# A change to a kernel

A Trainium2 kernel in raw Bass. Each change is traced through the code before it is run; then its result is given, and at the end why.

## The inputs

From the reference program:

~~~python
D_MODEL = 1024
BATCH = 1
SEQ = 512
DEPTH = 1
DEC_BATCH = 8
DEC_SEQ = 1
PAST_LEN = 4096
PAGE_SIZE = 128
MIX = D_MODEL
RET_WIDTH = MIX // 2
RET_HEADS = 4
RET_DK = RET_WIDTH // RET_HEADS
RET_DV = RET_WIDTH // RET_HEADS
RET_CHUNK = 128
CONV_WIDTH = MIX - RET_WIDTH
CONV_K = 3
IN_COLS = 4 * RET_WIDTH + 3 * CONV_WIDTH
ROPE_BASE = 10000.0
PEER_HEADS = 8
PEER_NKEYS = 128
PEER_NEXPERTS = PEER_NKEYS * PEER_NKEYS
PEER_DKEY = 256
PEER_HALF = PEER_DKEY // 2
PEER_TOPK = 16
PEER_BLOCK = 128
N_MOD = 6
EPS = 1e-6
kernel_name = "hybrid_retention_shortconv_peer_step"
_drawn_inputs = setup_inputs
def setup_inputs(seed: int = 0) -> dict:
    key = jax.random.key(seed)
    ks = jax.random.split(key, 24)
    f32 = jnp.float32
    nrm = lambda k, shape, s: jax.random.normal(k, shape, f32) * s
    D = D_MODEL
    return {
        "x_prompt": nrm(ks[0], (BATCH, SEQ, D), 1.0),
        "x_sample": nrm(ks[1], (DEC_BATCH, DEC_SEQ, D), 1.0),
        "c_prompt": nrm(ks[2], (BATCH, D), 1.0),
        "c_sample": nrm(ks[3], (DEC_BATCH, D), 1.0),
        "state_ret": nrm(ks[4], (DEPTH, DEC_BATCH, RET_HEADS, RET_DK, RET_DV), 0.5),
        "cache_conv": nrm(ks[5], (DEPTH, DEC_BATCH, CONV_K - 1, CONV_WIDTH), 1.0),
        "w_ada": nrm(ks[6], (DEPTH, D, N_MOD * D), 0.5 * D ** -0.5),
        "b_ada": nrm(ks[7], (DEPTH, N_MOD * D), 0.01),
        "g_pre1": 1.0 + nrm(ks[8], (DEPTH, D), 0.05),
        "g_post1": 1.0 + nrm(ks[9], (DEPTH, D), 0.05),
        "g_pre2": 1.0 + nrm(ks[10], (DEPTH, D), 0.05),
        "g_post2": 1.0 + nrm(ks[11], (DEPTH, D), 0.05),
        "w_in": nrm(ks[12], (DEPTH, D, IN_COLS), D ** -0.5),
        "w_out": nrm(ks[13], (DEPTH, MIX, D), MIX ** -0.5),
        "conv_w": nrm(ks[14], (DEPTH, CONV_K, CONV_WIDTH), CONV_K ** -0.5),
        "conv_b": nrm(ks[15], (DEPTH, CONV_WIDTH), 0.01),
        "w_q": nrm(ks[16], (DEPTH, D, PEER_HEADS * PEER_DKEY), D ** -0.5),
        "sub_keys": nrm(ks[17], (DEPTH, PEER_HEADS, 2, PEER_NKEYS, PEER_HALF), PEER_HALF ** -0.5),
        "u_tab": nrm(ks[18], (DEPTH, PEER_NEXPERTS, D), D ** -0.5),
        "v_tab": nrm(ks[19], (DEPTH, PEER_NEXPERTS, D), PEER_HEADS ** -0.5),
    }
def setup_inputs(seed=0):
    import zlib
    import numpy as np
    out = dict(_drawn_inputs(seed))
    spreads = {}
    factors = {'g_post2': 3.875, 'conv_b': 3.468}
    for name, (base, spread) in spreads.items():
        noise = np.random.default_rng([zlib.crc32(name.encode()), seed]).standard_normal(out[name].shape)
        drawn = base * np.exp(spread * noise) if base else spread * noise
        out[name] = __import__('jax').numpy.asarray(drawn.astype(out[name].dtype))
    for name, factor in factors.items():
        out[name] = (out[name] * factor).astype(out[name].dtype)
    return out
~~~

## The kernel

This version passes the check below. Parts that the changes do not touch are left out, as marked.

~~~python
from contextlib import ExitStack
import numpy as np
import concourse.bass as bass
from concourse import mybir
F32 = mybir.dt.float32
F32R = mybir.dt.float32r
U32 = mybir.dt.uint32
ALU = mybir.AluOpType
ACT = mybir.ActivationFunctionType
AX = mybir.AxisListType
P = 128
D = 1024
KD = D // P
SEQ = 512
NS = 8
T = SEQ + NS
TH = T // 2
# ... lines 18 to 21 left out
EPS = 1e-6
# ... lines 23 to 25 left out
PH = 8
NK = 128
TOPK = 16
HK = PH * TOPK
TT = 112
TILES = -(-T // TT)
ND = (TILES - 1) * TT
TG = T - ND
# ... lines 34 to 52 left out
def build(nc, xT, cT, w_ada, b_ada, gains, w_in, w_out, w_q, keysT, utab, vtab, s0, conv_s, conv_w,
# ... lines 54 to 56 left out
    with outer:
        def sb(stack, name, shape, dt=F32, side="left"):
            return stack.enter_context(nc.sbuf_tensor(name, shape, dt, side=side))
        def sem(name):
            return outer.enter_context(nc.semaphore(name))
# ... lines 62 to 66 left out
        co = sb(outer, "co", [P, 4, KD, 1 + NS])
        tsm = sb(outer, "tsm", [P, KD, NS])
        rs = sb(outer, "rs", [P, T])
        ones, ident, iota = cst[:, 0, :], cst[:, 1, :], cst[:, 2, :]
        ps = outer.enter_context(nc.psum_tensor("ps", [P, 8, 512], F32))
        def pair(n):
            return ps[:, 2 * n:2 * n + 2, 0:TH]
        def halves(ap):
            return ap.rearrange("p (a b) -> p a b", a=2)
        def residual(note, await_step, m, slot, x_ok):
            rs_of_samples = rs[:, SEQ:T].unsqueeze(1).to_broadcast([P, KD, NS])
            await_step(note(nc.vector.tensor_tensor(tsm[:], m[:, :, SEQ:T], rs_of_samples, ALU.mult)))
            await_step(note(nc.vector.tensor_tensor(tsm[:], tsm[:], co[:, slot, :, 1:1 + NS], ALU.mult)))
            nc.vector.tensor_tensor(x[:, :, SEQ:T], x[:, :, SEQ:T], tsm[:], ALU.add)
            scaled = []
            for k in range(KD + 1):
                if k < KD:
                    scaled.append(note(nc.vector.tensor_tensor(m[:, k, 0:SEQ], m[:, k, 0:SEQ], rs[:, 0:SEQ],
                                                               ALU.mult)))
                if k:
                    await_step(scaled[k - 1])
                    nc.vector.scalar_tensor_tensor(
                        x[:, k - 1, 0:SEQ], m[:, k - 1, 0:SEQ], co[:, slot, k - 1, 0:1], x[:, k - 1, 0:SEQ],
                        ALU.mult, ALU.add).then_inc(x_ok, 1)
# ... lines 91 to 94 left out
        io = dict(xT=xT, cT=cT, b_ada=b_ada, gains=gains, keysT=keysT, utab=utab, vtab=vtab, s0=s0,
# ... lines 96 to 99 left out
        mixer_stage(nc, sem, sb, pair, halves, residual, on_chip, hh, hl, qp, io,
                    {ADA: w_ada, WIN: w_in, WOUT: w_out, WQ: w_q})
        io["ahead"] = ahead_dram
        peer_stage(nc, sem, sb, pair, halves, residual, on_chip, hh, hl, packed, qp, io)
def mixer_stage(nc, sem, sb, pair, halves, residual, on_chip, hh, hl, qp, io, w_dram):
    x, h, mod, cst, gain, co, tsm, rs, ps = on_chip
    ones, ident = cst[:, 0, :], cst[:, 1, :]
    stack = ExitStack()
    with stack:
# ... lines 109 to 128 left out
        both = sb(stack, "both", [2 * (1 + NS), 1 + NS])
# ... lines 130 to 205 left out
        for n, (kind, at) in enumerate(order):
# ... lines 207 to 229 left out
        with nc.Block() as block:
            @block.sync
            def _(sp):
                sp.dma_start(cs[:], io["cT"]).then_inc(in_c, 16)
                def load(n):
                    kind, at = order[n]
                    if n >= NSLOT:
                        last = n - NSLOT
                        if last in split:
                            sp.wait_ge(wl_ok, split.index(last) + 1)
                        else:
                            sp.wait_ge(mod_mm, rows_at[last] + 1)
                    sp.dma_start(wr[:, n % NSLOT], w_dram[kind][at]).then_inc(w_slot[n % NSLOT], 16)
                load(0)
                sp.dma_start(x[:], io["xT"]).then_inc(in_x, 16)
                sp.dma_start(cst[:], io["consts"]).then_inc(in_cst, 16)
                for n in range(1, NSLOT):
                    load(n)
                for dst, name in ((bad[:], "b_ada"), (gain[:], "gains"), (cw[:], "conv_w"),
                                  (exs[:, :, 0:CK - 1, :], "conv_s"), (kde[:], "kdecay")):
                    sp.dma_start(dst, io[name]).then_inc(in_misc, 16)
                for n in range(NSLOT, len(order)):
                    load(n)
                    c = n - OUT_AT
                    if c == 0:
                        sp.wait_ge(blank_ok, 1)
                    if 0 <= c < CLEARS:
# ... lines 257 to 259 left out
                        sp.dma_start(io["gates"][g:g + size, :, i * wide:(i + 1) * wide]
                                     .rearrange("g p c a t -> p g (c a t)"),
                                     blank[:].unsqueeze(1).to_broadcast([P, size, TT * GB // 2])).then_inc(io["cleared"], 16)
                    if n == ROWS_1 + 2:
                        sp.dma_start(tg[:], io["trig"]).then_inc(in_trig, 16)
                    if n == ROWS_1 + 6:
                        for hd in range(2):
                            sp.dma_start(dec[:, hd, :], io["decay"][hd]).then_inc(in_dec[hd], 16)
                        sp.dma_start(state, io["s0"]).then_inc(in_state, 16)
                    if n == ROWS_1 + 14:
                        sp.wait_ge(rot_mul, 2 * RH)
                        sp.dma_start(sel, io["starts"]).then_inc(in_sel, 16)
            @block.tensor
            def _(pe):
                done = [0]
# ... lines 275 to 467 left out
            def _(act):
# ... lines 469 to 478 left out
                def high(i):
# ... lines 480 to 483 left out
                    nc.scalar.activation(wh[:, i % 2], wr[:, n % NSLOT], ACT.Copy).then_inc(wh_ok, 1)
                def root(n):
                    act.wait_ge(ms_ok, n)
                    nc.scalar.activation(rs[:], rs[:], ACT.Sqrt).then_inc(rt_ok, 1)
                def high_h(n, shift):
                    base = (n - 1) * (1 + KD)
                    act.wait_ge(hk_ok, base + 1)
                    nc.scalar.activation(hh[:, :, SEQ:T], tsm[:], ACT.Copy).then_inc(hh_ok, 1)
# ... lines 492 to 498 left out
                nc.scalar.activation(cp[:, :, 0:1 + NS], cs[:], ACT.Copy).then_inc(chi_ok, 1)
                high(0)
                act.wait_ge(in_x, 16)
                nc.scalar.activation(mix[:], x[:], ACT.Square).then_inc(sq_ok, 1)
# ... lines 503 to 510 left out
                for i in range(N_IN):
                    if i + 1 < N_IN:
                        high(IN_AT + i + 1)
                    if i == V_AT + 1:
                        act.wait_ge(v_mm, 2)
                        nc.scalar.activation(vt[:], ps[:, 0:CHUNKS, :], ACT.Copy).then_inc(v_ok, 1)
                        nc.scalar.activation(vs[:], ps[:, CHUNKS, :], ACT.Copy).then_inc(v_ok, 1)
# ... lines 518 to 531 left out
                nc.scalar.activation(hh[:, RH:KD], mix[:, RH:KD], ACT.Copy).then_inc(hc_ok, 1)
                high(HEADS_AT + 1)
                act.wait_ge(in_misc, 16 * 5)
                for hd in range(RH):
# ... lines 536 to 538 left out
                    for c in range(CHUNKS):
                        nc.scalar.activation(kd[:, c, :], ps[:, 4, c * P:(c + 1) * P], ACT.Copy,
                                             scale=kde[:, hd, c:c + 1]).then_inc(kd_ok, 1)
# ... lines 542 to 545 left out
                    nc.scalar.activation(qk[:, 1, hd, 0:SEQ], ps[:, 5, :], ACT.Copy).then_inc(o_ok, 1)
                    act.wait_ge(st_mm, hd + 1)
                    nc.scalar.activation(so[:, hd, :], ps[:, 6, 0:P], ACT.Copy).then_inc(st_ok, 1)
# ... lines 549 to 553 left out
                nc.scalar.activation(qk[:, 1, :, SEQ:T], ps[:, 2, 0:RH * NS].rearrange("p (h b) -> p h b", h=RH),
                                     ACT.Copy).then_inc(o_ok, 1)
                def high_rows(hd):
                    act.wait_ge(ret_ok, hd + 1)
                    nc.scalar.activation(hh[:, hd], mix[:, hd], ACT.Copy).then_inc(hh_ok, 1)
                for hd in range(RH):
# ... lines 560 to 564 left out
                    nc.scalar.activation(t1, qk[:, 1, hd, :], ACT.Square).then_inc(oq_ok, 1)
                    act.wait_ge(ve_ok, hd + 1)
                    nc.scalar.activation(t2, t2, ACT.Sqrt).then_inc(sd_ok, 1)
# ... lines 568 to 573 left out
                for b in range(KD):
# ... lines 575 to 578 left out
                    nc.scalar.activation(halves(mix[:, b, :]), pair((M0 + b) % RING), ACT.Square).then_inc(m_ok, 1)
                root(2)
                copy_rows(2)
                for k in range(KD):
                    act.wait_ge(x1_ok, k + 1)
                    nc.scalar.activation(mix[:, k], x[:, k], ACT.Square).then_inc(sq_ok, 1)
# ... lines 585 to 590 left out
                for b in range(2 * PH):
# ... lines 592 to 594 left out
                    nc.scalar.activation(halves(qp[:, b, :]), pair((Q2 + b) % RING), ACT.Copy).then_inc(qp_ok, 1)
                act.wait_ge(qp_ok, 2 * PH)
            @block.gpsimd
            def _(pool):
                nc.gpsimd.memset(ext[:, :, 0:CK - 1], 0.0).then_inc(zero_ok, 1)
                nc.gpsimd.memset(blank[:], 0.0).then_inc(blank_ok, 1)
                for n in range(2 * RH):
                    pool.wait_ge(rot_mul, n + 1)
                    nc.gpsimd.tensor_tensor(qk[:, n // RH, n % RH, :], mix[:, n % 2, :], mix[:, 2 + n % 2, :],
                                            ALU.add).then_inc(rot_ok, 1)
# ... lines 605 to 610 left out
                pool.dma_start(io["conv_p"], ext[:, :, SEQ:SEQ + CK - 1]).then_inc(stored, 16)
                pool.dma_start(io["conv_so"], exs[:, :, 1:CK, :]).then_inc(stored, 16)
# ... lines 613 to 615 left out
                for hd in range(2, RH):
                    pool.wait_ge(pr_ok, CHUNKS * (hd - 1))
                    pool.dma_start(dec[:, hd % 2, :], io["decay"][hd]).then_inc(in_dec[hd], 16)
                pool.wait_ge(st_ok, RH)
                pool.dma_start(io["ret_p"], so[:]).then_inc(stored, 16)
                pool.wait_ge(sn_ok, NS)
                pool.dma_start(io["ret_s"], state).then_inc(stored, 16)
                pool.wait_ge(stored, 16 * 4)
            @block.vector
            def _(dve):
                done = [0]
# ... lines 627 to 630 left out
                def await_step(n):
                    dve.wait_ge(steps, n)
                def link(ins):
                    await_step(note(ins))
# ... lines 635 to 660 left out
                def modulated(n, slot, shift, first_high):
# ... lines 662 to 664 left out
                    nc.vector.tensor_tensor(tsm[:], tsm[:], mod[:, shift * KD:(shift + 1) * KD, 1:1 + NS],
                                            ALU.add).then_inc(hk_ok, 1)
                    for k in range(KD + 2):
                        if k < KD:
                            nc.vector.scalar_tensor_tensor(h[:, k, 0:SEQ], x[:, k, 0:SEQ], co[:, slot, k, 0:1],
                                                           rs[:, 0:SEQ], ALU.mult, ALU.mult).then_inc(hk_ok, 1)
# ... lines 671 to 674 left out
                        if k >= 2:
                            dve.wait_ge(hh_ok, first_high + k)
                            nc.vector.scalar_tensor_tensor(
                                hl[:, k - 2, 0:SEQ], h[:, k - 2, 0:SEQ], mod[:, shift * KD + k - 2, 0:1],
                                hh[:, k - 2, 0:SEQ].bitcast(F32), ALU.add, ALU.subtract).then_inc(hl_ok, 1)
# ... lines 680 to 683 left out
                nc.vector.tensor_tensor(both[:], ident[0:2 * (1 + NS), 0:1 + NS],
                                        ident[0:2 * (1 + NS), 1 + NS:2 * (1 + NS)], ALU.add).then_inc(both_ok, 1)
# ... lines 686 to 696 left out
                for i in range(N_IN):
# ... lines 698 to 713 left out
                    if V_AT + 6 <= i < V_AT + 8:
                        dve.wait_ge(zero_ok, 1)
                        for b in range(WB * (i - V_AT - 6), WB * (i - V_AT - 5)):
# ... lines 717 to 723 left out
                            nc.vector.tensor_tensor(exs[:, b, CK - 1, :], xv[:, 1, SEQ - TH:TH],
                                                    c[:, SEQ:T], ALU.mult).then_inc(u_ok, 1)
                    if i >= V_AT + 8:
# ... lines 727 to 738 left out
                        for b in range(WB * (i - V_AT - 8), WB * (i - V_AT - 7)):
                            y = halves(mix[:, RH + b, :])
                            dve.wait_ge(proj_mm, B0 + b + 1)
                            nc.vector.tensor_tensor(y, pair((B0 + b) % RING), y, ALU.mult).then_inc(conv_ok, 1)
                low(HEADS_AT)
                for hd in range(RH):
# ... lines 745 to 747 left out
                    for c in range(CHUNKS):
                        dve.wait_ge(sc_mm, CHUNKS * hd + c + 1)
                        nc.vector.tensor_tensor(pr[:, c, 0:SEQ - c * P], ps[:, c, 0:SEQ - c * P],
                                                dec[:, hd % 2, 0:SEQ - c * P], ALU.mult).then_inc(pr_ok, 1)
# ... lines 752 to 754 left out
                for b in range(NS):
                    dve.wait_ge(vb_mm, b + 1)
                    for hd in range(RH):
                        last = nc.vector.scalar_tensor_tensor(
                            state[:, b, hd, :], ps[:, b % 2, hd * P:(hd + 1) * P],
                            qk[:, 1, hd, SEQ + b:SEQ + b + 1], state[:, b, hd, :], ALU.mult, ALU.add)
# ... lines 761 to 765 left out
                for hd in range(RH):
                    o = qk[:, 1, hd, :]
                    dve.wait_ge(mu_mm, hd + 1)
                    nc.vector.scalar_tensor_tensor(halves(o), pair(0), -1.0 / P, halves(o), ALU.mult, ALU.add)\
# ... lines 770 to 773 left out
                    nc.vector.tensor_scalar(halves(t2), pair(1), 1.0 / P, EPS, ALU.mult, ALU.add)\
                        .then_inc(ve_ok, 1)
                    dve.wait_ge(sd_ok, hd + 1)
                    link(nc.vector.reciprocal(t2, t2))
# ... lines 778 to 784 left out
                for i in range(1, D // WC):
                    low(OUT_AT + i)
                inverse_rms(2)
                residual(note, await_step, scr, 1, x1_ok)
# ... lines 789 to 795 left out
def peer_stage(nc, sem, sb, pair, halves, residual, on_chip, hh, hl, packed, qp, io):
    x, h, mod, cst, gain, co, tsm, rs, ps = on_chip
    ones, ident, iota = cst[:, 0, :], cst[:, 1, :], cst[:, 2, :]
# ... lines 799 to 805 left out
    PARTS = GB
# ... lines 807 to 825 left out
        last = -(-(c + 1) * CH // OH)
        return next(m for m in range(NK) if batches(m) >= last) + 6
    def summed(n):
        return 0 if n < G0 else min(HK, -(-(n - G0 + 1) * HK // (NK - G0 - 1)))
    stack, early = ExitStack(), ExitStack()
    with stack:
# ... lines 832 to 834 left out
        a = sb(stack, "a", [P, NA, T])
# ... lines 836 to 838 left out
        gate = sb(stack, "gate", [TT, TILES, HK])
        where = sb(stack, "where", [TT, TILES, HK], U32)
        row = sb(stack, "row", [TT, HK], U32)
        token = sb(stack, "token", [P, 2])
        on_q = qp[:].rearrange("p j t -> p (j t)")
        vg = on_q[0:TG, 0:NG * D].rearrange("p (n d) -> p n d", n=NG)
        packed.close()
        pairs = sb(stack, "pairs", [P, NP, 2, D], F32, "right")
# ... lines 847 to 863 left out
        posf = sb(early, "posf", [TT, HK])
        start = sb(early, "start", [TT, HK])
        over = sb(early, "over", [TT, HK])
        ex = sb(early, "ex", [TT, PH, TOPK])
        den = sb(early, "den", [TT, PH])
        pick = sb(early, "pick", [TT, 2, HK])
        spread = sb(early, "spread", [TT, SPREAD, 2, HK])
        flat = over
        quarter = start[:].bitcast(U32)
        pt = sb(early, "pt", [P, SPREAD, 3, TT])
        ga, eq = (on_q[:, n * NE * OH * P:(n + 1) * NE * OH * P].rearrange("p (e t n) -> p e t n", e=NE, t=OH)
                  for n in range(2))
        stage = sb(early, "stage", [P, 2, NK, CH])
        early.close()
        aa = sb(stack, "aa", [P, NV, GB, ND])
        gt = sb(stack, "gt", [P, NV, NCH, GB, CH])
        ch = sb(stack, "ch", [P, NL, ND], F32R)
# ... lines 881 to 888 stand in the diff
        uh_ok = sem("uh_ok")
        ul_ok = sem("ul_ok")
        w_mm = sem("w_mm")
        a_ok = sem("a_ok")
        a_kept = [sem(f"a_kept{n}") for n in range(NA)]
        s_mm = sem("s_mm")
        s_ok = sem("s_ok")
        steps = sem("peer_dve")
# ... lines 897 to 904 left out
        g_mm = sem("gate_mm")
        g_ok = sem("gate_ok")
        kept = [sem(f"kept{c}") for c in range(2)]
        aa_in = [sem(f"aa_in{n}") for n in range(NV)]
        g_in = [sem(f"g_in{n}") for n in range(NV)]
        c_ok = sem("c_ok")
        ch_ok = sem("ch_ok")
        cl_ok = sem("cl_ok")
# ... lines 913 to 924 stand in the diff
        products = io["ahead"].rearrange("n p t -> (n p t)")
        rows_of_a = products.rearrange("(g p t) -> g p t", p=P, t=GB * T)
        with nc.Block() as block:
            @block.sync
            def _(sp):
                def load(m):
                    if m >= NW:
                        sp.wait_ge(ul_ok, m - NW + 1)
                    src = io["utab"][m].rearrange("p k e -> p (k e)") if m < NK else io["vtab"][:, m - NK, :]
                    sp.dma_start(us[:, m % NW], src).then_inc(w_in[m % NW], 16)
                def load_pair(j):
                    if j < FIRST_PAIR + NP:
                        sp.wait_ge(w_mm, NK)
                    else:
                        sp.wait_ge(ul_ok, NK + 2 * (j - NP + 1))
                    for part in range(PARTS):
                        n, at = divmod(part, PARTS // 2)
                        columns = slice(at * 2 * D // PARTS, (at + 1) * 2 * D // PARTS)
                        sp.dma_start(pairs[:, j % NP, n, columns], io["vtab"][:, 2 * j + n, columns])\
                            .then_inc(v_in[j % NP], 16)
                def keep(m):
                    to, at = rows_of_a[m // GB], m % GB
                    sp.wait_ge(a_ok, m + 1)
                    for low, high, base in ((0, ND, 0), (ND, T, GB * ND)):
                        width = high - low
                        sp.dma_start(to[:, base + at * width:base + (at + 1) * width], a[:, m % NA, low:high])\
                            .then_inc(a_kept[m % NA], 16)
                def store(c):
                    sp.wait_ge(g_ok, -(-(c + 1) * CH // OH))
                    sp.dma_start(io["gates"][:, :, SCATTERED * TT // CH + c].rearrange("g p a t -> p g (a t)"),
                                 stage[:, c % 2].rearrange("p (g a) t -> p g (a t)", a=GB)).then_inc(kept[c % 2], 16)
                def coefficients(q):
                    if q == 0:
                        for i in range(SCATTERED):
                            sp.wait_ge(scattered[i], 16 * HK)
                        for c in range(2):
                            sp.wait_ge(kept[c], 16 * (SPREAD * TT // CH // 2))
                    if q >= NV:
                        sp.wait_ge(cl_ok, (q - NV + 1) * GB)
                    for n in range(GB * q, GB * (q + 1)):
                        sp.wait_ge(*stored(n))
                    for at in range(PARTS):
                        sp.dma_start(aa[:, q % NV, at], rows_of_a[q][:, at * ND:(at + 1) * ND])\
                            .then_inc(aa_in[q % NV], 16)
                    for at in range(PARTS):
                        some = slice(at * NCH // PARTS, (at + 1) * NCH // PARTS)
                        sp.dma_start(gt[:, q % NV, some], io["gates"][q, :, some]).then_inc(g_in[q % NV], 16)
                load(0)
                sp.dma_start(keys[:], io["keysT"]).then_inc(in_keys, 16)
# ... lines 974 to 982 left out
                            coefficients(q)
                for m in range(NK + 2 * FIRST_PAIR - 6, NK):
                    keep(m)
                for j in range(FIRST_PAIR, FIRST_PAIR + NP):
                    load_pair(j)
                for n in range(NK):
                    q, j = (n + 2) // GB + NV - 1, n // 2 + NP
                    if n % GB == GB - 2 and NV <= q < NGRP:
# ... lines 991 to 1000 stand in the diff
                    tile = slice(i * TT, min(T, (i + 1) * TT))
                    rows = tile.stop - tile.start
                    for m in range(first, past):
                        if i or m >= 2:
                            pe.wait_ge(s_ok, i * 4 + m - 1)
                        for j in range(4 * m, 4 * m + 4):
                            last = nc.tensor.matmul(ps[0:rows, m % 2, (j % 4) * NK:(j % 4 + 1) * NK], qp[:, j, tile],
                                                    keys[:, j, :], start=True, stop=True)
                        last.then_inc(s_mm, 1)
                def turn():
                    pe.wait_ge(pick_ok, TILES - 1)
                    pe.wait_ge(s_ok, 4 * TILES)
                    for i in range(SPREAD):
                        for j in range(3):
                            src = gate[:, SCATTERED + i, :] if j == 2 else spread[:, i, j, :]
                            last = nc.tensor.transpose(ps[:, i, j * TT:(j + 1) * TT], src, ident[0:TT, 0:TT])
                        last.then_inc(pt_mm, 1)
                def matrices(b):
# ... lines 1019 to 1023 left out
                    for t in range(OH):
                        last = nc.tensor.matmul(ps[:, b % 2, t * P:(t + 1) * P], ga[:, b % NE, t, :],
# ... lines 1026 to 1029 left out
                for m in range(NK):
# ... lines 1031 to 1033 left out
                    out = pair(1 + m % 3)
                    for k in range(KD):
                        hi, lo = (w[:, m % NH, k * P:(k + 1) * P] for w in (uh, ul))
                        for q, (w, r) in enumerate(((hi, hl), (hi, hh), (lo, hh))):
                            for half in range(2):
                                last = nc.tensor.matmul(out[:, half, :], w, r[:, k, half * TH:(half + 1) * TH],
# ... lines 1040 to 1053 left out
                for n in range(NK):
                    m = NK + n
                    pe.wait_ge(ul_ok, m + 1)
                    pe.wait_ge(cl_ok, n + 1)
                    for k in range(KD):
                        hi, lo = (w[:, m % NH, k * P:(k + 1) * P] for w in (uh, ul))
                        for q, (w, r) in enumerate(((hi, cl), (hi, ch), (lo, ch))):
                            last = nc.tensor.matmul(ps[:, k, 0:ND], w, r[:, n % NL, :],
                                                    start=(n == 0 and q == 0), stop=(n == NK - 1 and q == 2))
                        if n == NK - 1:
# ... lines 1064 to 1084 stand in the diff
                    act.wait_ge(*landed(m))
                    if m >= NH:
                        act.wait_ge(w_mm, m - NH + 1)
                    nc.scalar.activation(uh[:, m % NH], raw(m), ACT.Copy).then_inc(uh_ok, 1)
                def gelu(m):
                    act.wait_ge(w_mm, m + 1)
                    if m >= NA:
                        act.wait_ge(*stored(m - NA))
                    nc.scalar.activation(halves(a[:, m % NA]), pair(1 + m % 3), ACT.Gelu_apprx_tanh).then_inc(a_ok, 1)
                def scores(i, first, past):
                    if i and first == 0:
                        act.wait_ge(pick_ok, i)
                    for m in range(first, past):
                        act.wait_ge(s_mm, i * 4 + m + 1)
                        rows = min(TT, T - i * TT)
                        nc.scalar.activation(s[0:rows, 4 * m:4 * m + 4, :], ps[0:rows, m % 2, :]
                                             .rearrange("p (j n) -> p j n", n=NK), ACT.Copy).then_inc(s_ok, 1)
# ... lines 1102 to 1104 left out
                def copied(b):
                    act.wait_ge(g_mm, b + 1)
                    at, gates = b * OH, ps[:, b % 2, :].rearrange("p (t n) -> p t n", t=OH)
                    while at < (b + 1) * OH:
# ... lines 1109 to 1112 left out
                        last = nc.scalar.activation(
                            stage[:, c % 2, :, at - c * CH:upto - c * CH].rearrange("p n t -> p t n"),
                            gates[:, at - b * OH:upto - b * OH, :], ACT.Copy)
                        at = upto
                    last.then_inc(g_ok, 1)
                def high_coefficients(n):
# ... lines 1119 to 1121 left out
                    nc.scalar.activation(ch[:, n % NL], aa[:, n // GB % NV, n % GB], ACT.Copy).then_inc(ch_ok, 1)
# ... lines 1123 to 1125 left out
                for m in range(LAST):
# ... lines 1127 to 1132 left out
                    if m == B0 - 1:
                        for i in range(SPREAD):
                            act.wait_ge(pt_mm, i + 1)
                            nc.scalar.activation(pt[:, i], ps[:, i, 0:3 * TT].rearrange("p (j t) -> p j t", j=3),
                                                 ACT.Copy).then_inc(pt_ok, 1)
                    for i in range(TILES):
                        if i and m == score_block(i):
                            scores(i, 0, 2)
                        if i and m == score_block(i) + 1:
                            scores(i, 2, 4)
                        if m == exp_block(i):
# ... lines 1144 to 1160 stand in the diff
                gates = io["gates"].rearrange("g p c a t -> (g p c a t)").unsqueeze(1)
                words = products.unsqueeze(1)
                values = io["vtab"].rearrange("a b d -> (a b) d")
                pool.wait_ge(io["cleared"], 16 * CLEARS)
                for i, hd in [(0, hd) for hd in range(4)] + [(1 - n % 2, n // 2 + 4 * (n % 2)) for n in range(PH)]\
                        + [(1, hd) for hd in range(4, PH)]:
                    pool.wait_ge(pick_ok, i + 1)
                    if hd:
                        pool.wait_ge(scattered[i], 16 * TOPK * hd)
                    for r in range(hd * TOPK, (hd + 1) * TOPK):
                        nc.gpsimd.indirect_dma_start(
                            out=gates, out_offset=bass.IndirectOffsetOnAxis(ap=where[:, i, r:r + 1], axis=0),
                            in_=gate[:, i, r:r + 1], in_offset=None, compute_op=ALU.add).then_inc(scattered[i], 16)
# ... lines 1174 to 1177 left out
                for r in range(-GCH, HK):
                    if r + GCH < HK:
                        at = r + GCH
                        nc.gpsimd.indirect_dma_start(
                            out=ag[:, at:at + 1], out_offset=None, in_=words,
                            in_offset=bass.IndirectOffsetOnAxis(ap=where[0:TG, TILES - 1, at:at + 1], axis=0))\
                            .then_inc(ag_in[at // GCH], 16)
                    if r >= 0:
                        if r >= NG:
                            pool.wait_ge(fg_ok, r - NG + 1)
                        nc.gpsimd.indirect_dma_start(
# ... lines 1189 to 1194 stand in the diff
                lows = [0]
                calls = [0]
                sums = [0]
                def step(ins):
                    done[0] += 1
                    ins.then_inc(steps, 1)
                    return done[0]
                def await_step(n):
                    dve.wait_ge(steps, n)
                def settle():
                    dve.wait_ge(steps, done[0])
# ... lines 1206 to 1230 left out
                def choose(i):
                    sets = range(2 * PH)
                    calls[0] = 0
                    for j in sets:
# ... lines 1235 to 1238 left out
                        if j == 2 * PH - 1:
                            step(last)
                        between()
                    settle()
                    for j in sets:
                        last = nc.vector.match_replace(s2[:, j, :], top[:, j, 0:8], s[:, j, :], LOWEST)
                        if j == 2 * PH - 1:
                            step(last)
# ... lines 1247 to 1251 left out
                    for j in sets:
                        last = nc.vector.max(top[:, j, 8:16], s2[:, j, :])
                        if j == 2 * PH - 1:
                            step(last)
# ... lines 1256 to 1259 left out
                    while r < TOPK:
                        n = ROW.count(ROW[r])
                        w = ROW[r]
                        last = nc.vector.tensor_tensor(
                            cand[:, :, AT[r]:AT[r] + n * w].rearrange("p h (a b) -> p h a b", b=w),
                            both[:, 0, :, r:r + n].unsqueeze(3).to_broadcast([TT, PH, n, w]),
                            both[:, 1, :, 0:w].unsqueeze(2).to_broadcast([TT, PH, n, w]), ALU.add)
                        r += n
                    step(last)
# ... lines 1269 to 1271 left out
                    step(last)
# ... lines 1273 to 1276 left out
                    step(last)
                    step(nc.vector.tensor_copy(topf[:], topi[:]))
# ... lines 1279 to 1282 left out
                    step(last)
# ... lines 1284 to 1290 left out
                    step(last)
# ... lines 1292 to 1299 left out
                    step(last)
                    nc.vector.tensor_tensor(ex[:], best[:], best[:, :, 0:1].to_broadcast([TT, PH, TOPK]),
                                            ALU.subtract).then_inc(best_ok, 1)
                    settle()
                    step(nc.vector.tensor_copy(posf[:], pos[:].rearrange("p h k -> p (h k)")))
# ... lines 1305 to 1309 left out
                    nc.vector.tensor_scalar(over[:], posf[:], -float(AT[8]), 0.0, ALU.add, ALU.max)
                    step(nc.vector.tensor_tensor(work, posf[:].unsqueeze(2).to_broadcast([TT, HK, TOPK]),
                                                 starts.unsqueeze(1).to_broadcast([TT, HK, TOPK]), ALU.is_ge))
                    settle()
                    wide = work2[:, :, 0:8]
                    step(nc.vector.tensor_tensor(wide, work[:, :, 1:9],
                                                 widths.unsqueeze(1).to_broadcast([TT, HK, 8]), ALU.mult))
                    settle()
                    step(nc.vector.tensor_tensor(by_head(work), by_head(work),
                                                 diff[:].unsqueeze(2).to_broadcast(shape), ALU.mult))
                    step(nc.vector.tensor_reduce(start[:], wide, AX.X, ALU.add))
                    between(8)
                    await_step(done[0] - 1)
                    step(nc.vector.tensor_reduce(pick[:, 0, :], work, AX.X, ALU.add))
                    await_step(done[0] - 1)
                    step(nc.vector.tensor_tensor(start[:], start[:], over[:], ALU.add))
                    settle()
                    step(nc.vector.tensor_tensor(posf[:], posf[:], start[:], ALU.subtract))
                    settle()
                    step(nc.vector.tensor_tensor(work, posf[:].unsqueeze(2).to_broadcast([TT, HK, TOPK]),
                                                 iota[0:TT, 0:TOPK].unsqueeze(1).to_broadcast([TT, HK, TOPK]),
                                                 ALU.is_equal))
                    dve.wait_ge(ex_ok, i + 1)
                    step(nc.vector.tensor_reduce(den[:], ex[:], AX.X, ALU.add))
                    settle()
                    step(nc.vector.tensor_tensor(by_head(work), by_head(work),
                                                 keys_at[:, 1].unsqueeze(2).to_broadcast(shape), ALU.mult))
                    step(nc.vector.reciprocal(den[:], den[:]))
                    between(8)
                    settle()
                    nc.vector.tensor_tensor(gate[:, i, :].rearrange("p (h k) -> p h k", h=PH), ex[:],
                                            den[:].unsqueeze(2).to_broadcast([TT, PH, TOPK]), ALU.mult)
                    step(nc.vector.tensor_reduce(pick[:, 1, :], work, AX.X, ALU.add))
# ... lines 1343 to 1346 left out
                    step(nc.vector.tensor_scalar(quarter, pick[:, 1, :], 1.0 / GB, 0.625, ALU.mult, ALU.add))
                    if i == TILES - 1:
                        step(nc.vector.scalar_tensor_tensor(row[:], pick[:, 0, :], float(NK), pick[:, 1, :],
                                                            ALU.mult, ALU.add))
                    settle()
                    step(nc.vector.scalar_tensor_tensor(flat[:], quarter, float(P), pick[:, 0, :],
                                                        ALU.mult, ALU.add))
                    step(nc.vector.scalar_tensor_tensor(pick[:, 1, :], quarter, -float(GB), pick[:, 1, :],
                                                        ALU.mult, ALU.add))
                    settle()
                    wide, tall, base = (T, TG, GB * ND) if i == TILES - 1 else (ND, CH, i * TT * GB)
                    step(nc.vector.tensor_scalar(flat[:], flat[:], float(GB * wide),
                                                float(base + GB * tall - P * GB * wide), ALU.mult, ALU.add))
                    settle()
                    step(nc.vector.scalar_tensor_tensor(flat[:], pick[:, 1, :], float(tall), flat[:],
                                                        ALU.mult, ALU.add))
                    settle()
                    at = token[0:TT, 0:1] if i == TILES - 1 else token[0:TT, 1:2]
                    nc.vector.tensor_scalar(where[:, i, :], flat[:], at, None, ALU.add).then_inc(pick_ok, 1)
# ... lines 1366 to 1375 left out
                def gathered():
                    r = sums[0]
                    sums[0] += 1
                    if r % GCH == 0:
                        part = slice(r, r + GCH)
                        dve.wait_ge(ag_in[r // GCH], 16 * GCH)
                        step(nc.vector.tensor_tensor(ag[:, part], ag[:, part], gate[0:TG, TILES - 1, part], ALU.mult))
                        await_step(done[0])
                    dve.wait_ge(vg_in[r % NG], 16 * (r // NG + 1))
                    if r:
                        dve.wait_ge(fg_ok, r)
                    nc.vector.scalar_tensor_tensor(fg[:], vg[:, r % NG, :], ag[:, r:r + 1], fg[:],
                                                   ALU.mult, ALU.add).then_inc(fg_ok, 1)
                step(nc.vector.tensor_tensor(rs[:, 0:P], ident, iota, ALU.mult))
                await_step(done[0])
                step(nc.vector.tensor_reduce(token[:, 0:1], rs[:, 0:P], AX.X, ALU.add))
                await_step(done[0])
                step(nc.vector.tensor_scalar(token[:, 1:2], token[:, 0:1], float(CH), None, ALU.is_ge))
                for c in range(2, TT // CH):
                    await_step(done[0])
                    step(nc.vector.scalar_tensor_tensor(token[:, 1:2], token[:, 0:1], float(c * CH), token[:, 1:2],
                                                        ALU.is_ge, ALU.add))
                await_step(done[0])
                step(nc.vector.scalar_tensor_tensor(token[:, 1:2], token[:, 1:2], float((GB - 1) * CH), token[:, 0:1],
                                                    ALU.mult, ALU.add))
# ... lines 1401 to 1406 left out
                for m in range(lows[0], LAST):
                    n = m - NK
                    if n == -LEAD:
                        dve.wait_ge(kept[0], 16 * (SPREAD * TT // CH // 2))
                        dve.wait_ge(kept[1], 16 * (SPREAD * TT // CH // 2))
                        nc.vector.memset(fg[:], 0.0)
                    if 0 <= n + LEAD < NK:
                        coefficients(n + LEAD)
                    low()
                    if 0 <= n + 1 < NK:
# ... lines 1417 to 1434 stand in the diff
    f32 = np.float32
    a = {k: np.asarray(v) for k, v in inputs.items()}
    laid = {}
    def rows_to_partitions(m):
        return np.ascontiguousarray(m.reshape(-1, P, m.shape[-1]).transpose(1, 0, 2))
    def columns(w):
        return np.ascontiguousarray(w.reshape(KD, P, -1, WC).transpose(2, 1, 0, 3))
    tokens = np.concatenate([a["x_prompt"][0], a["x_sample"][:, 0]])
    laid["xT"] = rows_to_partitions(tokens.T)
    laid["cT"] = rows_to_partitions(np.concatenate([a["c_prompt"], a["c_sample"]]).T)
    laid["w_ada"] = columns(a["w_ada"][0])
    laid["b_ada"] = np.ascontiguousarray(a["b_ada"][0].reshape(-1, P).T)
    laid["gains"] = np.ascontiguousarray(
        np.stack([a[n][0].reshape(KD, P) for n in ("g_pre1", "g_post1", "g_pre2", "g_post2")]).transpose(2, 0, 1))
    laid["w_in"] = columns(a["w_in"][0])
    laid["w_out"] = columns(a["w_out"][0])
    laid["w_q"] = columns(a["w_q"][0])
    laid["keysT"] = np.ascontiguousarray(a["sub_keys"][0].reshape(2 * PH, NK, P).transpose(2, 0, 1))
    laid["utab"] = np.ascontiguousarray(a["u_tab"][0].reshape(NK, NK, KD, P).transpose(1, 3, 2, 0))
    laid["vtab"] = np.ascontiguousarray(a["v_tab"][0].reshape(NK, NK, D))
# ... lines 1455 to 1458 left out
    half = P // 2
    freqs = (f32(10000.0) ** (-np.arange(half, dtype=f32) / half)).astype(f32)
    where = np.concatenate([np.arange(SEQ), np.full(NS, PAST)]).astype(f32)
# ... lines 1462 to 1467 left out
    rel = np.arange(SEQ)[None, :] - np.arange(P)[:, None]
    laid["decay"] = np.where(rel >= 0, gamma[:, None, None] ** np.maximum(rel, 0), 0.0).astype(f32)
    age = SEQ - 1 - np.arange(SEQ).reshape(CHUNKS, P)
# ... lines 1471 to 1475 left out
    laid["consts"] = np.ascontiguousarray(np.stack(
        [np.ones((P, P)), np.eye(P), np.tile(np.arange(P), (P, 1)), rows]).transpose(1, 0, 2).astype(f32))
# ... lines 1478 to 1480 left out
    outs = {"yT": (P, KD, T), "ret_p": (P, RH, P), "conv_p": (P, RH, CK - 1), "ret_s": (P, NS, RH, P),
# ... lines 1482 to 1484 left out
    args["ahead_dram"] = nc.dram_tensor("ahead_dram", (AHEAD, P, T), F32, kind="Internal").ap()
    build(nc, **args)
    r = run_bass_kernel_spmd(nc, [laid], core_ids=[0]).results[0]
    y = r["yT"].transpose(2, 1, 0).reshape(T, D)
    return (y[None, :SEQ], y[SEQ:, None, :],
# ... lines 1490 to 1493 left out
~~~

## The check

Each version is built for the chip and then run in the instruction-level simulator with its race detector on. The run must end, and the outputs must be finite and agree with the reference within bounds. A version can fail by a data race, a semaphore race, a deadlock, NaN or inf, wrong values, a read of memory that it has not written, or a refusal by the build. The simulator fills memory that was never written with NaN and refuses most reads of bytes that still belong to an earlier tile. The race detector takes semaphore waits and drains, with what follows from them, as order. Queue order serves between TensorE's matmuls and transposes, except in the row-tile case below; on another engine it does not order a compute instruction's write after an earlier compute instruction's read, whatever the distance. It also counts as data races, when nothing orders them, two engines on one PSUM bank and 32-partition quadrant, reads included; two matmuls from different row tiles of one tiling mode into one bank and quadrant; and two Pool instructions in which different Q7 cores both read or both write the same 16 partitions, the cores being counted from each operand's start partition. A wait on an engine's compute instruction covers its earlier compute instructions. Most reads of SBUF or PSUM bytes last written under another tensor's name are refused, padding included.

## Change 1, to the kernel above

~~~diff
--- before.py
+++ after.py
@@ -881,8 +881,13 @@
         cl = sb(stack, "cl", [P, NL, ND], F32R)
         fg = sb(stack, "fg", [TG, D])
         ag = sb(stack, "ag", [TG, HK])
+        gr = sb(stack, "gr", [TG, 1])
+        dr = sb(stack, "dr", [TT, ND // TT])
         acc = h
         squares = qp[:, 0:KD, :]
+        gathered_squares = on_q[0:TG, KD * T:KD * T + D]
+        TP = SEQ - ND
+        ON_POOL = (0, 2, 4)
         in_keys = sem("in_keys")
         w_in = [sem(f"w_in{n}") for n in range(NW)]
         v_in = [sem(f"v_in{n}") for n in range(NP)]
@@ -913,12 +918,19 @@
         ag_in = [sem(f"ag_in{n}") for n in range(HK // GCH)]
         vg_in = [sem(f"vg_in{n}") for n in range(NG)]
         fg_ok = sem("fg_ok")
+        gms_ok = sem("gms_ok")
+        grt_ok = sem("grt_ok")
+        fn_ok = sem("fn_ok")
         f_mm = sem("f_mm")
         f_ok = sem("f_ok")
         fsq_ok = sem("fsq_ok")
+        sum_ok = sem("sum_ok")
         ft_mm = sem("ft_mm")
-        fss_mm, fms_ok, frt_ok = (sem(n) for n in ("fss_mm", "fms_ok", "frt_ok"))
+        fss_mm, fms_ok, frt_ok, fr_ok = (sem(n) for n in ("fss_mm", "fms_ok", "frt_ok", "fr_ok"))
+        fb_mm = sem("fb_mm")
+        t_ok = sem("t_ok")
         y_ok = sem("y_ok")
+        yp_ok = sem("yp_ok")
         y_out = sem("y_out")
         def stored(n):
             return a_kept[n % NA], 32 * (n // NA + 1)
@@ -991,10 +1003,13 @@
                         coefficients(q)
                     if n % 2 and FIRST_PAIR + NP <= j < NK // 2:
                         load_pair(j)
-                for k in range(0, KD, 2):
-                    sp.wait_ge(y_ok, k + 2)
-                    sp.dma_start(io["yT"][:, k:k + 2], x[:, k:k + 2]).then_inc(y_out, 16)
-                sp.wait_ge(y_out, 16 * KD // 2)
+                for k in range(KD):
+                    if k in ON_POOL:
+                        sp.wait_ge(yp_ok, ON_POOL.index(k) + 1)
+                    else:
+                        sp.wait_ge(y_ok, k + 1 - len([n for n in ON_POOL if n < k]))
+                    sp.dma_start(io["yT"][:, k], x[:, k]).then_inc(y_out, 16)
+                sp.wait_ge(y_out, 16 * KD)
             @block.tensor
             def _(pe):
                 def scores(i, first, past):
@@ -1064,21 +1079,25 @@
                             last.then_inc(f_mm, 1)
                     if n < NK - 1:
                         last.then_inc(w_mm, 1)
-                pe.wait_ge(fg_ok, HK)
+                pe.wait_ge(fn_ok, 1)
+                pe.wait_ge(f_ok, 2)
+                pe.wait_ge(fsq_ok, 2)
                 for k in range(KD):
-                    pe.wait_ge(f_ok, k // 4 + 1)
-                    pe.wait_ge(fsq_ok, k // 4 + 1)
-                    last = nc.tensor.transpose(ps[:, k // 4, k % 4 * TG:(k % 4 + 1) * TG], fg[:, k * P:(k + 1) * P],
-                                               ident[0:TG, 0:TG])
-                    if k % 4 == 3:
-                        last.then_inc(ft_mm, 1)
-                pe.wait_ge(f_ok, 4)
-                pe.wait_ge(fsq_ok, KD + 2)
-                for k in range(KD):
-                    for half in range(2):
-                        last = nc.tensor.matmul(pair(1)[:, half, :], ones, squares[:, k, half * TH:(half + 1) * TH],
-                                                start=(k == 0), stop=(k == KD - 1))
+                    columns = fg[:, k * P:(k + 1) * P]
+                    nc.tensor.transpose(ps[:, 0, k * TP:(k + 1) * TP], columns[0:TP], ident[0:TP, 0:TP])
+                    last = nc.tensor.transpose(ps[:, 1, ND + k * NS:ND + (k + 1) * NS], columns[TP:TG],
+                                               ident[TP:TG, TP:TG])
+                last.then_inc(ft_mm, 1)
+                pe.wait_ge(sum_ok, 1)
+                for c in range(ND // TT):
+                    last = nc.tensor.matmul(ps[0:TT, 1, c:c + 1], squares[:, 0, c * TT:(c + 1) * TT], ones[:, 0:1],
+                                            start=True, stop=True)
                 last.then_inc(fss_mm, 1)
+                pe.wait_ge(fr_ok, 1)
+                for c in range(ND // TT):
+                    last = nc.tensor.matmul(ps[:, 1, c * TT:(c + 1) * TT], dr[:, c:c + 1].to_broadcast([TT, P]),
+                                            ident[0:TT, 0:TT], start=True, stop=True)
+                last.then_inc(fb_mm, 1)
             @block.scalar
             def _(act):
                 def high(m):
@@ -1144,17 +1163,13 @@
                             exponential(i)
                     if 0 <= m + LEAD - NK + 1 < NK:
                         high_coefficients(m + LEAD - NK + 1)
-                act.wait_ge(fg_ok, HK)
+                act.wait_ge(gms_ok, 1)
+                nc.scalar.activation(gr[:], gr[:], ACT.Sqrt).then_inc(grt_ok, 1)
                 for k in range(KD):
                     act.wait_ge(f_mm, k + 1)
                     nc.scalar.activation(squares[:, k, 0:ND], ps[:, k, 0:ND], ACT.Square).then_inc(fsq_ok, 1)
-                for q in range(2):
-                    act.wait_ge(ft_mm, q + 1)
-                    nc.scalar.activation(squares[:, 4 * q:4 * q + 4, ND:T],
-                                         ps[:, q, 0:4 * TG].rearrange("p (k t) -> p k t", k=4), ACT.Square)\
-                        .then_inc(fsq_ok, 1)
                 act.wait_ge(fms_ok, 1)
-                nc.scalar.activation(rs[:], rs[:], ACT.Sqrt).then_inc(frt_ok, 1)
+                nc.scalar.activation(dr[:], dr[:], ACT.Sqrt).then_inc(frt_ok, 1)
                 act.wait_ge(frt_ok, 1)
             @block.gpsimd
             def _(pool):
@@ -1189,6 +1204,10 @@
                             out=vg[:, r % NG, :], out_offset=None, in_=values,
                             in_offset=bass.IndirectOffsetOnAxis(ap=row[0:TG, r:r + 1], axis=0))\
                             .then_inc(vg_in[r % NG], 16)
+                for n, k in enumerate(ON_POOL):
+                    pool.wait_ge(t_ok, k + 1)
+                    nc.gpsimd.tensor_tensor(x[:, k, 0:ND], x[:, k, 0:ND], acc[:, k, 0:ND], ALU.add).then_inc(yp_ok, 1)
+                pool.wait_ge(yp_ok, len(ON_POOL))
             @block.vector
             def _(dve):
                 done = [0]
@@ -1417,18 +1436,54 @@
                         low_coefficients(n + 1)
                     while n >= 0 and sums[0] < summed(n):
                         gathered()
+                step(nc.vector.tensor_tensor(gathered_squares, fg[:], fg[:], ALU.mult))
+                await_step(done[0])
+                step(nc.vector.tensor_reduce(gr[:], gathered_squares, AX.X, ALU.add))
+                await_step(done[0])
+                nc.vector.tensor_scalar(gr[:], gr[:], 1.0 / D, EPS, ALU.mult, ALU.add).then_inc(gms_ok, 1)
+                dve.wait_ge(grt_ok, 1)
+                step(nc.vector.reciprocal(gr[:], gr[:]))
+                await_step(done[0])
+                nc.vector.tensor_scalar(fg[:], fg[:], gr[:], None, ALU.mult).then_inc(fn_ok, 1)
+                for k in range(2):
+                    dve.wait_ge(f_mm, k + 1)
+                    nc.vector.tensor_copy(acc[:, k, 0:ND], ps[:, k, 0:ND]).then_inc(f_ok, 1)
+                for k in range(1, KD):
+                    dve.wait_ge(fsq_ok, k + 1)
+                    last = nc.vector.tensor_tensor(squares[:, 0, 0:ND], squares[:, 0, 0:ND], squares[:, k, 0:ND],
+                                                   ALU.add)
+                    if k < KD - 1:
+                        await_step(step(last))
+                last.then_inc(sum_ok, 1)
+                dve.wait_ge(ft_mm, 1)
+                step(nc.vector.tensor_tensor(
+                    acc[:, :, ND:SEQ], ps[:, 0, :].rearrange("p (k t) -> p k t", k=KD),
+                    co[:, 3, :, 0:1].to_broadcast([P, KD, TP]), ALU.mult))
+                step(nc.vector.tensor_tensor(tsm[:], ps[:, 1, ND:SEQ].rearrange("p (k t) -> p k t", k=KD),
+                                             co[:, 3, :, 1:1 + NS], ALU.mult))
+                dve.wait_ge(fss_mm, 1)
+                nc.vector.tensor_scalar(dr[:], ps[0:TT, 1, 0:ND // TT], 1.0 / D, EPS, ALU.mult, ALU.add)\
+                    .then_inc(fms_ok, 1)
+                await_step(done[0])
+                nc.vector.tensor_tensor(x[:, :, ND:SEQ], x[:, :, ND:SEQ], acc[:, :, ND:SEQ], ALU.add)
+                dve.wait_ge(frt_ok, 1)
+                nc.vector.reciprocal(dr[:], dr[:]).then_inc(fr_ok, 1)
+                nc.vector.tensor_tensor(x[:, :, SEQ:T], x[:, :, SEQ:T], tsm[:], ALU.add)
+                dve.wait_ge(fb_mm, 1)
+                def scaled(k):
+                    m = acc[:, k, 0:ND] if k < 2 else ps[:, k, 0:ND]
+                    nc.vector.scalar_tensor_tensor(acc[:, k, 0:ND], m, co[:, 3, k, 0:1], ps[:, 1, 0:ND],
+                                                   ALU.mult, ALU.mult).then_inc(t_ok, 1)
+                def added(k):
+                    if k in ON_POOL:
+                        return
+                    dve.wait_ge(t_ok, k + 1)
+                    nc.vector.tensor_tensor(x[:, k, 0:ND], x[:, k, 0:ND], acc[:, k, 0:ND], ALU.add).then_inc(y_ok, 1)
                 for k in range(KD):
-                    dve.wait_ge(fsq_ok, k + 1)
-                    nc.vector.tensor_copy(acc[:, k, 0:ND], ps[:, k, 0:ND]).then_inc(f_ok, 1)
-                for q in range(2):
-                    dve.wait_ge(fsq_ok, KD + q + 1)
-                    nc.vector.tensor_copy(acc[:, 4 * q:4 * q + 4, ND:T],
-                                          ps[:, q, 0:4 * TG].rearrange("p (k t) -> p k t", k=4)).then_inc(f_ok, 1)
-                dve.wait_ge(fss_mm, 1)
-                nc.vector.tensor_scalar(halves(rs[:]), pair(1), 1.0 / D, EPS, ALU.mult, ALU.add).then_inc(fms_ok, 1)
-                dve.wait_ge(frt_ok, 1)
-                await_step(step(nc.vector.reciprocal(rs[:], rs[:])))
-                residual(step, await_step, acc, 3, y_ok)
+                    scaled(k)
+                    if k:
+                        added(k - 1)
+                added(KD - 1)
 def kernel(**inputs):
     from concourse import bacc
     from concourse.bass_utils import run_bass_kernel_spmd
~~~

### Trace

1. The diff, hunk by hunk.
 - Allocations: adds `gr` [72,1], `dr` [112,4], `gathered_squares` (columns 4160 to 5183 of `on_q`), TP = 512-448 = 64, and ON_POOL = (0,2,4).
 - Semaphores: adds gms_ok, grt_ok, fn_ok, sum_ok, fr_ok, fb_mm, t_ok, yp_ok.
 - Sync: eight stores of `x[:, k]`, gated by yp_ok or y_ok.
 - Tensor: 16 transposes into banks 0 and 1, four column sums into bank 1 columns 0..3, four broadcasts into bank 1 columns 0..447.
 - Scalar: a root on `gr`, then the squares of banks 0..7, then a root on `dr`; the squares of the transposed tail go.
 - Pool: three adds into `x`.
 - Vector: normalises `fg`, copies banks 0 and 1, sums the squares, scales the tail, then the main part.

2. Shapes. T = 520, TT = 112, TILES = 5, ND = 448, TG = 72, ND // TT = 4. `on_q` has 16·520 = 8320 columns, so 4160+1024 = 5184 fits and is disjoint from `squares` (0..4159). The bank 0 transposes fill 8·64 = 512 columns. Bank 1 gets 448+8·8 = 512. All are in range.

3. Operand legality. `columns[TP:TG]` and `ident[TP:TG, TP:TG]` both start at partition 64, and the diagonal block of `ident` is an identity. The row-0 transposes go to bank 0 and the row-64 transposes to bank 1, so the two row tiles of these transposes never share a bank. The [112,1] sum uses all 128 rows with `ones[:, 0:1]`. The broadcast gives out[m,n] = dr[n,c], which is the wanted row. The Pool adds touch SBUF only. These close.

4. Who orders the reuse of `fg`? The removed lines `pe.wait_ge(fg_ok, HK)` and `act.wait_ge(fg_ok, HK)` were the waits on the last gathered sum. Now Vector itself reads it in `tensor_tensor(gathered_squares, fg[:], fg[:], ALU.mult)`. The last `gathered()` increments fg_ok to 128, and the printed tail has no wait for 128 before this read. The Trainium skill's VectorE page says the drain does not make a same-engine read after write safe. The sums reach HK at n = 126, since ceil((126-G0+1)·128/(127-G0)) = 128, so the n = 127 trip intervenes with `low()`. Its waits are in lines left out, so this place stays open and is not relied on.

5. The first two banks in the new tail. Scalar issues, for k = 0: `act.wait_ge(f_mm, 1)`, then `activation(squares[:, 0, 0:ND], ps[:, 0, 0:ND], ACT.Square)`. Vector issues, for k = 0: `dve.wait_ge(f_mm, 1)`, then `tensor_copy(acc[:, 0, 0:ND], ps[:, 0, 0:ND])`. Both read bank 0 on all four quadrants.

6. Does an earlier handshake order them? Scalar waits for gms_ok, roots `gr` and increments grt_ok, then goes on to the squares. Vector waits for grt_ok, runs the reciprocal, scales `fg` (fn_ok) and copies. The wait on grt_ok covers Scalar up to the root only, and the squares come after it. Scalar's squares wait on f_mm alone, which TensorE raises. The removed Vector line was `dve.wait_ge(fsq_ok, k + 1)` before each copy, and it did order copy k after square k. In the new loop fsq_ok first appears after both copies, in `for k in range(1, KD)`. So square 0 and copy 0 have no order either way. For k = 1 the wait is f_mm 2 on both sides, with the same result in bank 1. Cross pairs such as square 0 against copy 1 are in different banks.

7. Does this count? The Trainium skill's PSUM page says that two engines on one bank and quadrant collide, ScalarE read with VectorE read included. The check counts reads too. A Scalar read and a Vector read of the same bytes would be harmless in SBUF, but not here. This is a bank conflict.

8. Bank 1 later. TensorE increments ft_mm on its last transpose, waits for sum_ok 1, and writes `ps[0:TT, 1, c:c + 1]`. Vector increments sum_ok on its last square addition, then waits for ft_mm and reads `ps[:, 1, ND:SEQ]` into `tsm`. Can the sum matmuls overlap that read? Their only wait, sum_ok, precedes the read on Vector. Vector waits for fss_mm only after the read. Columns 0..3 and 448..511 differ, but the bank and partitions 0..111 are shared. No semaphore orders the pair, so this is a second bank conflict.

9. The transposes themselves wait for f_ok 2 and fsq_ok 2, so banks 0 and 1 are free of readers by then. Their start clears only status bits, and banks 2..7 keep their results for `scaled`. The broadcasts wait for fr_ok, which follows Vector's reads of `ps[0:TT, 1, 0:4]` and of columns 448..511. These close.

10. The main part. `scaled(k)` waits for fb_mm through program order and reads banks k and 1 for k ≥ 2. The skill's PSUM page says a VectorE instruction may take only one tensor input from PSUM, the second being read as zeros. Here `m` is `ps[:, k, 0:ND]` and the last input is `ps[:, 1, 0:ND]` for k = 2..7: two PSUM tensor inputs in one `scalar_tensor_tensor`. For k = 0 and 1, `m` is `acc` and the form is legal. Whether the build, the simulator or neither objects is not stated; on the chip the values would be wrong.

11. Output counts. y_ok serves k = 1,3,5,6,7 with thresholds 1,2,3,4,5, and yp_ok serves 0,2,4 with 1,2,3. For k = 7 the threshold is 8-3 = 5, equal to the increments made. t_ok reaches 8, and Pool waits for 1,3,5. Stores total 8·16 = 128. No cycle appears: Vector's sum needs squares, the squares need f_mm, and the transposes need fn_ok and f_ok, all of them raised earlier.

12. Weighing. The two bank conflicts of steps 6 and 8 follow from printed waits on every schedule, and the one of step 6 comes first. The double PSUM input of step 10 could instead be refused at build, if the builder checks it, or give wrong values; the printed lines do not show such a check. The forecast is a data race, on Scalar's square and Vector's copy of bank 0.

Verdict before the run: it fails with a data race (chance of passing: 4 in 100).

### Result

The version was refused by the build.

~~~text
AssertionError: scalar_tensor_tensor: in0 and in1 cannot both be in PSUM; an instruction reads at most one non-scalar input from PSUM (copy one to SBUF first)
  line 103, in build: peer_stage(nc, sem, sb, pair, halves, residual, on_chip, hh, hl, packed, qp, io)
  line 1211, in peer_stage: @block.vector
  line 1483, in _: scaled(k)
  line 1475, in scaled: nc.vector.scalar_tensor_tensor(acc[:, k, 0:ND], m, co[:, 3, k, 0:1], ps[:, 1, 0:ND],
~~~

## Trying a fix

Step 10 found it: lines 1483 and 1475 are its `scaled(k)`, whose in0 `m` and in1 `ps[:, 1, 0:ND]` both lie in PSUM from k = 2. Copying that shared row to `rs` cures every k. Steps 4, 6 and 8 leave orders that the patch also supplies.

~~~diff
--- before.py
+++ after.py
@@ -1090,4 +1090,5 @@
                 last.then_inc(ft_mm, 1)
                 pe.wait_ge(sum_ok, 1)
+                pe.wait_ge(f_ok, 3)
                 for c in range(ND // TT):
                     last = nc.tensor.matmul(ps[0:TT, 1, c:c + 1], squares[:, 0, c * TT:(c + 1) * TT], ones[:, 0:1],
@@ -1437,4 +1438,5 @@
                     while n >= 0 and sums[0] < summed(n):
                         gathered()
+                dve.wait_ge(fg_ok, HK)
                 step(nc.vector.tensor_tensor(gathered_squares, fg[:], fg[:], ALU.mult))
                 await_step(done[0])
@@ -1447,5 +1449,5 @@
                 nc.vector.tensor_scalar(fg[:], fg[:], gr[:], None, ALU.mult).then_inc(fn_ok, 1)
                 for k in range(2):
-                    dve.wait_ge(f_mm, k + 1)
+                    dve.wait_ge(fsq_ok, k + 1)
                     nc.vector.tensor_copy(acc[:, k, 0:ND], ps[:, k, 0:ND]).then_inc(f_ok, 1)
                 for k in range(1, KD):
@@ -1460,6 +1462,6 @@
                     acc[:, :, ND:SEQ], ps[:, 0, :].rearrange("p (k t) -> p k t", k=KD),
                     co[:, 3, :, 0:1].to_broadcast([P, KD, TP]), ALU.mult))
-                step(nc.vector.tensor_tensor(tsm[:], ps[:, 1, ND:SEQ].rearrange("p (k t) -> p k t", k=KD),
-                                             co[:, 3, :, 1:1 + NS], ALU.mult))
+                nc.vector.tensor_tensor(tsm[:], ps[:, 1, ND:SEQ].rearrange("p (k t) -> p k t", k=KD),
+                                        co[:, 3, :, 1:1 + NS], ALU.mult).then_inc(f_ok, 1)
                 dve.wait_ge(fss_mm, 1)
                 nc.vector.tensor_scalar(dr[:], ps[0:TT, 1, 0:ND // TT], 1.0 / D, EPS, ALU.mult, ALU.add)\
@@ -1471,7 +1473,8 @@
                 nc.vector.tensor_tensor(x[:, :, SEQ:T], x[:, :, SEQ:T], tsm[:], ALU.add)
                 dve.wait_ge(fb_mm, 1)
+                await_step(step(nc.vector.tensor_copy(rs[:, 0:ND], ps[:, 1, 0:ND])))
                 def scaled(k):
                     m = acc[:, k, 0:ND] if k < 2 else ps[:, k, 0:ND]
-                    nc.vector.scalar_tensor_tensor(acc[:, k, 0:ND], m, co[:, 3, k, 0:1], ps[:, 1, 0:ND],
+                    nc.vector.scalar_tensor_tensor(acc[:, k, 0:ND], m, co[:, 3, k, 0:1], rs[:, 0:ND],
                                                    ALU.mult, ALU.mult).then_inc(t_ok, 1)
                 def added(k):
~~~

Each `scaled(k)` now has at most one PSUM tensor, and the copy into `rs` is awaited. Copies follow squares through fsq_ok; the sums follow Vector's `tsm` read through f_ok 3; `fg` is read after fg_ok reaches HK. `tsm` no longer counts in steps, but frt_ok still covers it before its use. No cycle or new allocation arises. The risk left is the transposes' two row tiles, which no run has tried yet. Chance of passing: 85 in 100.

The patched version passed the check.

The run confirms that the patched version builds and passes; it was not run on a chip. The patch cures the refused operand pair, and keeps the change's split of the tail. The hunks for steps 4, 6 and 8 were not tried alone, and step 4's wait rests on an open place. The patch gives up the overlap of the sum matmuls with the `tsm` read. By the printed waits, raising `sum_ok` from that read would also order the pair; that was not tried.

## Why change 1 failed

The Trainium skill's page "PSUM — Partial Sum Buffer" gives the deciding rule: a VectorE instruction may take at most one tensor input from PSUM, and pointer scalars do not count. Before the change, the end of Vector's code moved each PSUM result into `acc` or `rs` with an instruction that had one tensor input, so the products in `residual` took all their operands from SBUF.

On a chip. The build refuses this version, so no program exists and nothing reaches a chip.

The trace in hindsight. Step 12 went wrong. Step 10 had the operands and the rule, then left open "whether the build, the simulator or neither objects", and step 12 ranked the bank conflicts first. A race can be reported only in a program that the build has produced, and the check lists a refusal by the build among the failures.

The conflicts of steps 6 and 8 follow from the printed waits, but no run reported them. The patched version orders both pairs, by `dve.wait_ge(fsq_ok, k + 1)` and `pe.wait_ge(f_ok, 3)`. It also closes step 4's open place with `dve.wait_ge(fg_ok, HK)`; whether the left-out lines already gave that order is not shown. The counts of steps 2 and 11 hold on a recount.

To carry over. When a change makes a Vector instruction read results directly from PSUM, list the memory of each tensor input on every branch of the loop, and rank an operand that breaks the one-PSUM-input limit above any race, because the build, which refused this `scalar_tensor_tensor`, comes before the race detector.
